# A change to a kernel

A Trainium2 kernel in Tile for eight cores. Each change is traced through the code before it is run; then its result is given, and at the end why.

## The inputs

From the reference program:

~~~python
D_MODEL = 1024
BATCH = 1
SEQ = 256
DEPTH = 4
N_MIXERS = 4
D_FF = 2816
EPS = 1e-6
MASK_VALUE = -1e30
DIL_PATTERNS = ((128, 1), (512, 4), (2048, 16))
N_GROUPS_A = len(DIL_PATTERNS)
HEADS_PER_GROUP = 8
HEAD_DIM_A = 64
ATTN_WIDTH = HEADS_PER_GROUP * HEAD_DIM_A
BAND_BLOCK = 64
CONV_WIDTH = 31
FOURIER_GROUPS = 4
FOURIER_GROUP_DIM = D_MODEL // FOURIER_GROUPS
GLA_HEADS = 4
GLA_DK = D_MODEL // 2
GLA_DV = D_MODEL
GLA_HEAD_K = GLA_DK // GLA_HEADS
GLA_HEAD_V = GLA_DV // GLA_HEADS
GLA_GATE_RANK = 16
GLA_TAU = 16.0
GLA_CHUNK = 64
N_ATTN_LAYERS = (DEPTH + 3) // 4
N_CONV_LAYERS = (DEPTH + 2) // 4
N_FOURIER_LAYERS = (DEPTH + 1) // 4
N_GLA_LAYERS = DEPTH // 4
kernel_name = "hybrid_interleaved_bidir_encoder"
F32 = jnp.float32
_drawn_inputs = setup_float32
def setup_float32(seed: int = 0) -> dict:
    key = jax.random.key(0)
    ks = iter(jax.random.split(key, 32))
    def nrm(shape, fan_in):
        return jax.random.normal(next(ks), shape, F32) * (fan_in ** -0.5)
    def gain(shape):
        return 1.0 + 0.02 * jax.random.normal(next(ks), shape, F32)
    def bias(shape, scale=0.02):
        return scale * jax.random.normal(next(ks), shape, F32)
    D = D_MODEL
    return {
        "x": jax.random.normal(next(ks), (BATCH, SEQ, D), F32),
        "norm_g": gain((DEPTH, 3, D)),
        "final_norm_g": gain((D,)),
        "ffn_w1": nrm((DEPTH, 2, D, D_FF), D),
        "ffn_w3": nrm((DEPTH, 2, D, D_FF), D),
        "ffn_w2": nrm((DEPTH, 2, D_FF, D), D_FF),
        "attn_w_qkv": nrm((N_ATTN_LAYERS, D, N_GROUPS_A * 3 * ATTN_WIDTH), D),
        "attn_w_o": nrm((N_ATTN_LAYERS, ATTN_WIDTH, D), ATTN_WIDTH),
        "conv_w_pw1": nrm((N_CONV_LAYERS, D, 2 * D), D),
        "conv_b_pw1": bias((N_CONV_LAYERS, 2 * D)),
        "conv_w_dw": nrm((N_CONV_LAYERS, CONV_WIDTH, D), CONV_WIDTH),
        "conv_b_dw": bias((N_CONV_LAYERS, D)),
        "conv_ln_g": gain((N_CONV_LAYERS, D)),
        "conv_ln_b": bias((N_CONV_LAYERS, D)),
        "conv_w_pw2": nrm((N_CONV_LAYERS, D, D), D),
        "conv_b_pw2": bias((N_CONV_LAYERS, D)),
        "fnet_w": nrm((N_FOURIER_LAYERS, D, D), D),
        "fnet_b": bias((N_FOURIER_LAYERS, D)),
        "gla_w_in": nrm((N_GLA_LAYERS, D, 2 * GLA_DK + 2 * GLA_DV), D),
        "gla_w_a1": nrm((N_GLA_LAYERS, 2, D, GLA_GATE_RANK), D),
        "gla_w_a2": nrm((N_GLA_LAYERS, 2, GLA_GATE_RANK, GLA_DK), GLA_GATE_RANK),
        "gla_b_a": bias((N_GLA_LAYERS, 2, GLA_DK), 0.1),
        "gla_norm_g": gain((N_GLA_LAYERS, GLA_DV)),
        "gla_w_o": nrm((N_GLA_LAYERS, GLA_DV, D), GLA_DV),
    }
def setup_float32(seed=0):
    import zlib
    import numpy as np
    out = dict(_drawn_inputs(seed))
    spreads = {}
    factors = {'final_norm_g': 2.773,
     'conv_b_pw1': 4.027,
     'conv_ln_g': 4.01,
     'conv_ln_b': 4.43,
     'conv_b_pw2': 2.822,
     'fnet_b': 3.279,
     'gla_b_a': 3.538,
     'gla_norm_g': 8.0}
    for name, (base, spread) in spreads.items():
        noise = np.random.default_rng([zlib.crc32(name.encode()), seed]).standard_normal(out[name].shape)
        drawn = base * np.exp(spread * noise) if base else spread * noise
        out[name] = __import__('jax').numpy.asarray(drawn.astype(out[name].dtype))
    for name, factor in factors.items():
        out[name] = (out[name] * factor).astype(out[name].dtype)
    return out
def setup_inputs():
    return {k: jnp.asarray(v).astype(jnp.bfloat16) for k, v in setup_float32(0).items()}
~~~

## The kernel

This version passes the check below. Parts that the changes do not touch are left out, as marked.

~~~python
import numpy as np
import ml_dtypes
from concourse import mybir
import concourse.bass as bass
BF = mybir.dt.bfloat16
F32 = mybir.dt.float32
U8 = mybir.dt.uint8
ACT = mybir.ActivationFunctionType
ALU = mybir.AluOpType
AX = mybir.AxisListType
GROUPS = [list(range(8))]
EPS = 1e-6
# ... lines 13 to 62 left out
    same = (j // 64) == (i // 64)
    return np.stack([same & (j <= i), same & (j > i)], axis=1).astype(np.uint8)
def kernel(tc, ins, outs):
    nc = tc.nc
    V, S, T, P, SP = nc.vector, nc.scalar, nc.tensor, nc.gpsimd, nc.sync
# ... lines 68 to 79 left out
    ):
        PB = {"up": 3, "y": 2, "m": 3}
        def bk(tag, name=None, dt=F32, n=512):
            return ps.tile([128, n], dt, tag=tag, bufs=PB[tag], name=name or tag)
# ... lines 84 to 86 left out
        def gate(inst, after):
            if after is not None:
                tc.add_manual_dep(
                    inst.ins, after.ins.name,
                    mybir.DependencyInfo(mybir.DependencyClass.Sync, mybir.DependencyReason.DATA),
                    reason="paced load")
        def load(dst, src, after=None):
            i = SP.dma_start(out=dst, in_=src)
            gate(i, after)
            return i
        mms, clock = [], [0.0]
        def MM(o, w, x, start, stop):
            m = T.matmul(o, w, x, start=start, stop=stop, skip_group_check=True)
            clock[0] += x.shape[-1] / 2000.0
            mms.append((clock[0], m))
            return m
# ... lines 103 to 113 left out
        def paced(pieces, lo=0.0, hi=0.95):
            cs = [cost(p[1]) for p in pieces]
            done, k = 0.0, 0
            for p, c in zip(pieces, cs):
# ... lines 118 to 121 left out
                load(p[0], p[1], mms[k][1])
            mms.clear()
            clock[0] = 0.0
        def warm(n):
            w = bk("m", "warm")
            for _ in range(n):
                T.matmul(w[:, 0:128], ones[:], ones[:], start=True, stop=True, skip_group_check=True)
        feed = []
        def drip(n, inst):
            for _ in range(min(n, len(feed))):
                p = feed.pop(0)
                load(p[0], p[1], inst)
        def follow(inst, first):
            tc.add_manual_dep(
                inst.ins, first.ins.name,
                mybir.DependencyInfo(mybir.DependencyClass.NoSync, mybir.DependencyReason.DATA),
                reason="send order")
        def now(pieces):
            for p in pieces:
                load(p[0], p[1])
        ident = wp.tile([128, 128], BF, name="ident")
        ones = wp.tile([128, 128], BF, name="ones")
        V.memset(ones[:], 1.0 / 1024)
        mones = wp.tile([128, 1], BF, name="mones")
        V.memset(mones[:], -1.0 / 1024)
        xs = wp.tile([128, 2, 1024], BF, name="xs", tag="sh1")
# ... lines 148 to 157 stand in the diff
            w1 = fw.tile([128, 8, 352], BF, name="w1")
            w3 = fw.tile([128, 8, 352], BF, name="w3")
            w2 = fw.tile([128, 3, 1024], BF, name="w2")
            s1 = ins["ffn_w1"][l, k].rearrange("(c p) f -> p c f", p=128)
            s3 = ins["ffn_w3"][l, k].rearrange("(c p) f -> p c f", p=128)
            ffw[n] = (w1, w3, w2)
            out = []
            for c in range(0, 8, 2):
                out.append((w1[:, c : c + 2], s1[:, c : c + 2]))
                out.append((w3[:, c : c + 2], s3[:, c : c + 2]))
            for c in range(3):
                r = min(128, 352 - c * 128)
# ... lines 170 to 176 stand in the diff
        load(vec1[0:12, :], ins["norm_g"].rearrange("l k (r p) -> r (l k) p", p=128)[bass.ds(pid, 1)][0])
        load(vec1[12:13, :], ins["final_norm_g"].rearrange("(r p) -> r p", p=128)[bass.ds(pid, 1)])
        vec2 = wp.tile([64, 128], BF, name="vec2")
        VO = {}
        def load_vecs():
            out = []
            r = 0
            def put(nm, n, src):
                nonlocal r
                VO[nm] = r
                out.append((vec2[r : r + n, :], src))
                r += n
            put("wdw", 31, ins["conv_w_dw"][0])
            bp = ins["conv_b_pw1"].rearrange("o (t r p) -> r (o t) p", t=2, p=128)
            put("bpw1", 2, bp[bass.ds(pid, 1)].rearrange("r t p -> (r t) p"))
            put("bdw", 1, ins["conv_b_dw"][:, :])
            put("lng", 1, ins["conv_ln_g"][:, :])
            put("lnb", 1, ins["conv_ln_b"][:, :])
            put("bpw2", 1, ins["conv_b_pw2"][:, :])
            put("fb", 1, ins["fnet_b"][:, :])
            put("ba", 2, ins["gla_b_a"][0])
            put("gn", 1, ins["gla_norm_g"][:, :])
            return out
        dist = wp.tile([128, 6, 256], BF, name="dist", tag="sh2")
        sdiag = wp.tile([128, 6, 128], BF, name="sdiag")
        wqkv = wp.tile([128, 8, 576], BF, name="wqkv", tag="sh3")
        wo = wp.tile([64, 1024], BF, name="wo", tag="sh4")
        def load_attn():
            out = []
            src = ins["attn_w_qkv"][0].rearrange("(c p) (t r d) -> r t p c d", p=128, r=8, d=64)
            order = [0, 3, 1, 4, 6, 7, 2, 5, 8]
            for n, t in enumerate(order):
                out.append((wqkv[:, :, n * 64 : n * 64 + 64], src[bass.ds(pid, 1), t][0]))
            for t in range(2):
                out.append((dist[:, t * 3 : t * 3 + 3, :], c_dist[:, t * 768 : t * 768 + 768].rearrange("p (a b) -> p a b", b=256)))
            out.append((wo[:], ins["attn_w_o"][0]))
# ... lines 213 to 215 left out
        def load_conv():
            out = []
            src = ins["conv_w_pw1"][0].rearrange("(c p) (t r d) -> r t p c d", p=128, r=8, d=128)
            for t in range(2):
                out.append((wpw1[:, :, t * 128 : t * 128 + 128], src[bass.ds(pid, 1), t][0]))
            src = ins["conv_w_pw2"][0].rearrange("(c p) d -> p c d", p=128)
# ... lines 222 to 226 left out
        def load_four():
            out = []
            src = ins["fnet_w"][0].rearrange("(c p) d -> p c d", p=128)
            for c in range(0, 8, 4):
                out.append((wf[:, c : c + 4], src[:, c : c + 4]))
# ... lines 232 to 235 left out
        gw = wp.tile([128, 8, 640], BF, name="gw", tag="sh3")
        ga1 = wp.tile([128, 8, 32], BF, name="ga1")
        ga2 = wp.tile([32, 256], BF, name="ga2")
        gwo = wp.tile([128, 1024], BF, name="gwo", tag="sh4")
        gmask = wp.tile([128, 2, 128], U8, name="gmask")
        def load_gla():
            out = []
            src = ins["gla_w_in"][0].rearrange("(c p) (r d) -> r p c d", p=128, d=128)
            idx = [head, head + 4, head * 2 + 8 + half, head * 2 + 9 - half, pid + 16]
            for n, t in enumerate(idx):
                for c in range(0, 8, 4):
                    out.append((gw[:, c : c + 4, n * 128 : n * 128 + 128], src[bass.ds(t, 1), :, c : c + 4][0]))
            for d in range(2):
                out.append((ga1[:, :, d * 16 : d * 16 + 16], ins["gla_w_a1"][0, d].rearrange("(c p) r -> p c r", p=128)))
                out.append((ga2[d * 16 : d * 16 + 16, d * 128 : d * 128 + 128], ins["gla_w_a2"][0, d]))
            out.append((gwo[:], ins["gla_w_o"][0]))
# ... lines 252 to 255 left out
        ones256 = wp.tile([128, 1], BF, name="ones256")
        V.memset(ones256[:], 1.0 / 256)
        mhalf = wp.tile([128, 2], F32, name="mhalf")
        V.memset(mhalf[:], -0.5)
        identf = wp.tile([128, 128], F32, name="identf")
        V.tensor_copy(identf[:], ident[:])
        HALF = range(2)
# ... lines 263 to 290 stand in the diff
            V.tensor_copy(gown[:, 0, :], pt[:, 0:13])
            V.tensor_scalar(gown[:, 1, :], pt[:, 0:13], 0.5, None, op0=ALU.mult)
            pt = bk("m", "xops", BF, 1024)
            for t in HALF:
                T.transpose(pt[:, t * 128 : t * 128 + 128], xo[:, t, :], ident[:])
            for t in HALF:
                h[t] = ac.tile([128, 128], F32, name=f"h{t}")
                V.tensor_copy(h[t][:], pt[:, t * 128 : t * 128 + 128])
        def own_g(n, half=0):
            return gown[:, half, n : n + 1]
        def rcol(parts):
            rc = ac.tile([128, 1], F32, name="rc", bufs=4)
            V.reduce_sum(rc[:], parts, AX.X)
            P.tensor_tensor(rc[:], rc[:], mhalf[:, 0:1], ALU.pow)
            return rc
        def brow(cols, name="rs", dt=F32):
            n = cols.shape[1]
            bp = bk("m", "bp")
            for i in range(n):
                MM(bp[:, i * 128 : i * 128 + 128], cols[:, i : i + 1].to_broadcast([128, 128]), identf[:], True, True)
# ... lines 311 to 317 stand in the diff
        def slot(part=2):
            if pending:
                for _ in range(part):
                    if next(pending[0], None) is None:
                        pending.clear()
                        break
        def scaled(base, gi):
            hp = ac.tile([128, 128], F32, name="hp", bufs=4)
            V.tensor_scalar(hp[:], base, own_g(gi), None, op0=ALU.mult)
            return hp
        def send_state(cc, t, src, scale, base, hp, gi, sems, dst, sqd):
            hg = ac.tile([128, 128], BF, name="hg", bufs=4)
            V.scalar_tensor_tensor(hg[:], src, own_g(gi, int(scale == 0.5)), hp[:], op0=ALU.mult, op1=ALU.add)
            hn = ac.tile([128, 128], F32, tag=f"h{t}", name=f"h{t}")
# ... lines 332 to 345 stand in the diff
            so = ac.tile([128, 1], F32, name="so", bufs=4)
            V.tensor_scalar(so[:], sp[:, 0:1], EPS / 8.0, None, op0=ALU.add)
            i2 = cc.remote_dma_broadcast_einops(sqd[:], so[:], remote_sem=sems[1], repeat="R p f -> S p (R f)")
            cc.wait_inc(sems[0], i1, acquire=[dst[:]])
            cc.wait_inc(sems[1], i2, acquire=[sqd[:]])
            h[t], hT[t], ssq[t] = hn, dst, sqd
        def out_tiles(t):
            dst = ac.tile([128, 8, 128], BF, tag=f"hT{t}", name=f"hT{t}")
            sqd = ac.tile([128, 8], F32, tag=f"ssq{t}", name=f"ssq{t}")
            return dst, sqd
        def evac(t, ys):
            y = ac.tile([128, 8, 128], BF, tag=f"ys{t}", name=f"ys{t}")
            V.tensor_copy(y[:, 0:4, :], ys[0][:].rearrange("p (c s) -> p c s", c=4))
            S.copy(y[:, 4:8, :], ys[1][:].rearrange("p (c s) -> p c s", c=4))
            return y
        def reduce_send(t, y, scale, gi):
            z = ac.tile([128, 8, 128], BF, tag=f"z{t}", name=f"z{t}")
            dst, sqd = out_tiles(t)
# ... lines 364 to 375 stand in the diff
        def direct_send(t, src, base, hp, gi):
            dst, sqd = out_tiles(t)
            with tc.collective(replica_groups=GROUPS, shared_outs=[dst[:], sqd[:]], sems=2, stream=f"s{t}") as cc:
                yield from send_state(cc, t, src, 1.0, base, hp, gi, cc.sems, dst, sqd)
        def out_mm(w, x):
            ys = [bk("y"), bk("y")]
            for d in range(8):
                MM(ys[d // 4][:, (d % 4) * 128 : (d % 4) * 128 + 128], w[:, d * 128 : d * 128 + 128], x, True, True)
            return ys
        def out_proj(t, ys, scale, gi, w0=14, w1=16):
            y = evac(t, ys)
            if t == 1:
                warm(w0)
                slot(1)
                warm(w1)
                slot()
            start(reduce_send(t, y, scale, gi))
        def ffn(gi, nl):
            w1, w3, w2 = ffw.pop(nl)
            def up_half(t, fi, cs):
                f0, fn = FT[fi]
                for c in cs:
                    MM(ups[fi][:fn, 0:128], w1[:, c, f0 : f0 + fn], hT[t][:, c, :], c == 0, c == 7)
                    MM(ups[fi][:fn, 128:256], w3[:, c, f0 : f0 + fn], hT[t][:, c, :], False, c == 7)
            def scale_up(fi):
                f0, fn = FT[fi]
                tt = ac.tile([128, 2, 128], BF, name="tt", bufs=4)
                V.tensor_tensor(tt[:fn], ups[fi][:fn, 0:256].rearrange("p (a s) -> p a s", a=2),
                                rs[:fn].to_broadcast([fn, 2, 128]), ALU.mult)
                sg = ac.tile([128, 128], BF, name="sg", bufs=4)
                S.activation(sg[:fn], tt[:fn, 0, :], ACT.Silu)
                return tt, sg
            def gate_up(fi, tt, sg):
                fn = FT[fi][1]
                V.tensor_tensor(act[:fn, fi, :], sg[:fn], tt[:fn, 1, :], ALU.mult)
            def down(fi):
                f0, fn = FT[fi]
                for d in range(8):
                    MM(ys[d // 4][:, (d % 4) * 128 : (d % 4) * 128 + 128], w2[:fn, fi, d * 128 : d * 128 + 128], act[:fn, fi, :],
                       fi == 0 and d % 4 == 0, fi == 2)
            for t in HALF:
# ... lines 417 to 428 stand in the diff
                gate_up(1, *s1)
                up_half(t, 2, range(4, 8))
                s2 = scale_up(2)
                ys = [bk("y"), bk("y")]
                down(0)
                slot()
                gate_up(2, *s2)
# ... lines 436 to 446 stand in the diff
                def sreg(t, o):
                    return sps[t][o // 2][:, (o % 2) * 256 : (o % 2) * 256 + 256]
                def put_bias(t):
                    for o, g in enumerate(GO):
                        for q in range(2):
                            MM(sreg(t, o), sdiag[:, g * 2 + q, :], dist[:, t * 3 + g, :], q == 0 and o != 1, False)
                qk = mp.tile([128, 4, 256], BF, name="qk", bufs=1)
                vs = mp.tile([128, 2, 192], BF, name="vs", bufs=1)
                def project(t):
                    put_bias(t)
                    s = slice(t * 128, t * 128 + 128)
                    rc = rcol(ssq[t][:])
                    ab = bk("m", "ab")
                    for c in range(8):
                        for i in range(2):
                            MM(ab[:, i * 128 : i * 128 + 128], wqkv[:, c, i * 128 : i * 128 + 128], hT[t][:, c, :], c == 0 and i == 0, c == 7)
                    cd = bk("m", "cd")
                    if t == 1:
                        for c in range(8):
                            for i in range(2):
                                MM(cd[:64, i * 128 : i * 128 + 128], wqkv[:, c, 256 + i * 64 : 320 + i * 64], hT[t][:, c, :], c == 0 and i == 0, c == 7)
                    rs = brow(rc[:])
                    r = rs[:, 0, :]
                    V.scalar_tensor_tensor(qk[:, 0, s], ab[:, 0:128], 0.125, r, op0=ALU.mult, op1=ALU.mult)
                    V.tensor_tensor(qk[:, 1, s], ab[:, 128:256], r, ALU.mult)
                    if t == 0:
                        slot(1)
                    else:
                        vals(t, rc)
                    if t == 0:
                      for c in range(8):
                        for i in range(2):
                            MM(cd[:64, i * 128 : i * 128 + 128], wqkv[:, c, 256 + i * 64 : 320 + i * 64], hT[t][:, c, :], c == 0 and i == 0, c == 7)
                    V.scalar_tensor_tensor(qk[:64, 2, s], cd[:64, 0:128], 0.125, r[:64], op0=ALU.mult, op1=ALU.mult)
                    V.tensor_tensor(qk[:64, 3, s], cd[:64, 128:256], r[:64], ALU.mult)
                    if t == 0:
                        slot()
                        vals(t, rc)
# ... lines 485 to 497 left out
                mx, pr, sm, dg, pT, tp, op, oT, ys = ([None, None] for _ in range(9))
# ... lines 499 to 504 left out
                for t in HALF:
                    pr[t] = mp.tile([128, 768], BF, name="pr")
                    sm[t] = mp.tile([128, 2], F32, name="smx")
# ... lines 508 to 545 left out
        def prep_vecs():
            pt = bk("m", "vps", BF, 1024)
# ... lines 548 to 561 left out
        def prep_four(units):
            for u in units:
                pt = bk("m", "abp")
# ... lines 565 to 571 left out
        def conv(gi):
            with tc.sbuf_pool(name="mp_conv", bufs=2, reuse_waits="tile") as mp:
                cv, zc, zq, zb, hb, zst, zT, var, ms = ([None, None] for _ in range(9))
                def glu(t):
                    rc = rcol(ssq[t][:])
                    up = bk("up", "cup")
# ... lines 578 to 595 left out
                def stats(t):
                    zst[t] = mp.tile([128, 8, 3], F32, name="zst")
                    with tc.collective(replica_groups=GROUPS, shared_outs=[zst[t][:]], sems=1, stream=f"s{t}") as cc:
# ... lines 599 to 602 left out
                        so = mp.tile([128, 3], F32, name="zso")
                        V.tensor_copy(so[:], st[:, 0:3])
                        i1 = cc.remote_dma_broadcast_einops(zst[t][:], so[:], remote_sem=cc.sems[0], repeat="R p f -> S p R f")
                        cc.wait_inc(cc.sems[0], i1, acquire=[zst[t][:]])
# ... lines 607 to 632 left out
                def gather(t, za):
                    with tc.collective(replica_groups=GROUPS, shared_outs=[zT[t][:]], sems=1, stream=f"s{t}") as cc:
                        i1 = cc.remote_dma_broadcast_einops(zT[t][:], za[:], remote_sem=cc.sems[0], repeat="R p f -> S p R f")
                        cc.wait_inc(cc.sems[0], i1, acquire=[zT[t][:]])
                    return cc.last_trigger
                def project(t):
                    pw = bk("up", "pw")
                    for c in range(8):
                        MM(pw[:, 0:128], wpw2[:, c, :], zT[t][:, c, :], c == 0, c == 7)
                    return direct_send(t, pw[:, 0:128], hb[t][:], hp[t], gi)
# ... lines 643 to 645 left out
                slot(1)
                warm(6)
                cv[0] = bk("y", "cv")
                taps(0, 0, 113, range(16), True)
                slot()
                taps(0, 0, 113, range(16, 31), True)
                glu(1)
                warm(10)
# ... lines 654 to 660 left out
                drip(2, stats(0))
# ... lines 662 to 665 left out
                drip(1, stats(1))
                prep_four(range(3, 4))
                warm(4)
                za = norm(0)
                drip(2, gather(0, za))
                hp[0] = scaled(hb[0][:], gi)
                prep_four(range(4, 6))
                warm(6)
                moments(1)
                center(1)
                warm(8)
# ... lines 677 to 683 stand in the diff
                t1 = gather(1, z1)
                follow(t1, t0)
                drip(2, t1)
# ... lines 687 to 693 stand in the diff
                vs = mp.tile([128, 2, 256], BF, name="fvs", bufs=1)
                hb, hp, rc, fo = ([None, None] for _ in range(4))
                for t in HALF:
                    rc[t] = rcol(ssq[t][:])
                    vp = bk("up", "fv")
                    for c in range(8):
                        MM(vp[:, 0:256], hT[t][:, c, :], wab[:, c, :], c == 0, c == 7)
                    if t == 0:
                        slot(1)
                        warm(14)
                        slot()
                        warm(16)
                    V.tensor_scalar(vs[:, t, :], vp[:, 0:256], rc[t][:], None, op0=ALU.mult)
                    hb[t] = mp.tile([128, 128], F32, name="hb2")
                    V.tensor_scalar(hb[t][:], h[t][:], vc("fb"), None, op0=ALU.add)
                    hp[t] = scaled(hb[t][:], gi)
                warm(10)
                sends = []
                for t in HALF:
                    fo[t] = bk("y", "fo")
                    for k in range(4):
                        st, cs = k // 2, k % 2
# ... lines 716 to 722 stand in the diff
                next(g)
                warm(8)
                pending.append(g)
        msk = wp.tile([128, 128], F32, name="msk")
        msx = wp.tile([128, 130], F32, name="msx")
        for m, c in ((msk, 64), (msx, 65)):
            V.memset(m[:], 1.0)
            V.memset(m[:].rearrange("p (n c) -> p n c", c=c)[:, :, 0:1], 0.0)
        def gla(gi):
            with tc.sbuf_pool(name="mp_gla", bufs=2, reuse_waits="tile") as mp:
                K16, QS = 1.0 / 16.0, 128.0 ** -0.5
                ops, vs, sr, ew, pm, ks, sm4, rc_, r_, lr_, qk_, zp_, rp_, vp_, qp_, sl_, rs_, cx, lx, qi = ([None, None] for _ in range(20))
                def nc4(x):
                    return x.rearrange("p (n c) -> p n c", c=64)
                def project(t):
                    rc = rc_[t]
                    lr = bk("m", "lr")
                    for c in range(8):
                        MM(lr[:32, 0:128], ga1[:, c, :], hT[t][:, c, :], c == 0, c == 7)
                    qp = bk("up", "qkp")
                    def some(cs):
                        for c in cs:
                            for i in range(2):
                                MM(qp[:, i * 128 : i * 128 + 128], gw[:, c, i * 128 : i * 128 + 128], hT[t][:, c, :], c == 0 and i == 0, c == 7)
                    some(range(4))
                    rs = brow(rc[:])
                    some(range(4, 6))
                    if t == 0:
                        slot(1)
                    rs_[t] = rs
                    r_[t] = r = rs[:, 0, :]
                    lrs = mp.tile([32, 128], BF, name="lrs")
                    V.tensor_tensor(lrs[:], lr[:32, 0:128], r[:32], ALU.mult)
                    zp_[t] = zp = bk("m", "zp")
                    for d in HALF:
                        MM(zp[:, d * 128 : d * 128 + 128], ga2[:, d * 128 : d * 128 + 128], lrs[:], True, True)
                    some(range(6, 8))
                    qp_[t] = qp
# ... lines 761 to 768 left out
                def gate(t):
                    rp = bk("up", "grp")
                    for c in range(8):
                        MM(rp[:, 0:128], gw[:, c, 512:640], hT[t][:, c, :], c == 0, c == 7)
                    rp_[t] = mp.tile([128, 128], F32, name="grr")
                    V.tensor_tensor(rp_[t][:], rp[:, 0:128], r_[t], ALU.mult)
# ... lines 775 to 842 left out
                def scores(t):
                    sp = bk("m", "gsp")
                    for d in HALF:
                        MM(sp[:, d * 128 : d * 128 + 128], ops[t][:, 1, d, :], ops[t][:, 0, d, :], True, True)
                    for d in HALF:
                        V.copy_predicated(pm[t][:], gmask[:, d, :], sp[:, d * 128 : d * 128 + 128])
                sb = mp.tile([128, 2, 3, 256], BF, name="gsb", bufs=1)
                us = {}
                def update(d, step):
                    nck = (step, 3 - step)[d]
                    t, r0 = nck // 2, (nck % 2) * 64
                    up = bk(("up", "y")[d], "gup")
                    MM(up[:, 0:256], ks[t][r0 : r0 + 64, d, :], vs[t][r0 : r0 + 64, :], True, True)
                    li = (nck % 2) * 64 + (63, 0)[d]
                    dst = sb[:, d, 0, :]
                    if step:
                        us[d, step] = mp.tile([128, 256], F32, name=f"gust{d}{step}", bufs=1)
                        dst = us[d, step][:]
                    S.activation(dst, up[:, 0:256], ACT.Copy, scale=ew[t][:, 0, d, li : li + 1])
                def state(d, step):
                    nck = (step, 3 - step)[d]
                    V.scalar_tensor_tensor(sb[:, d, step, :], sb[:, d, step - 1, :], sm4[nck // 2][:, d, nck % 2, 1:2], us[d, step][:], op0=ALU.mult, op1=ALU.add)
                def across(t):
                    qi[t] = mp.tile([128, 2, 2, 64], BF, name="gqi")
                    for d, nl in (((0, 1), (1, 0), (1, 1)), ((0, 0), (0, 1), (1, 0)))[t]:
                        V.tensor_scalar(qi[t][:, d, nl, :], ops[t][:, 0, d, nl * 64 : nl * 64 + 64], sm4[t][:, d, nl, 0:1], None, op0=ALU.mult)
                def values_out(t):
                    vs[t] = mp.tile([128, 256], BF, name="gvs")
                    S.activation(vs[t][:], vp_[t][:, 0:256], ACT.Copy, scale=rc_[t][:])
                S.preload_act_table_set("natural_log_exp_and_others")
                rc_[0] = rcol(ssq[0][:])
                gns = mp.tile([128, 1], F32, name="gns", bufs=1)
                V.tensor_scalar(gns[:], vc("gn"), QS, None, op0=ALU.mult)
                for t in HALF:
                    cx[t] = mp.tile([128, 2, 65], F32, name="gcx")
                    lx[t] = mp.tile([128, 2, 65], F32, name="glx")
                    V.memset(lx[t][:, :, 0:1], 0.0)
                    pm[t] = mp.tile([128, 128], BF, name="gpm")
# ... lines 881 to 899 stand in the diff
                queries(1)
                vp_[1] = values(1)
                keys(0)
                next(g0)
                d1 = decay(1, diffs(1, *l1))
                next(d1)
                next(d1)
                gate(1)
# ... lines 908 to 936 stand in the diff
                    op[t] = bk("up", "gop")
                    for hf in range(2):
                        MM(op[t][:, hf * 128 : hf * 128 + 128], vs[t][:, hf * 128 : hf * 128 + 128], pm[t][:], True, False)
                        mm = []
                        for nck in (2 * t, 2 * t + 1):
                            if nck > 0:
                                mm.append((0, nck - 1, nck % 2))
                            if nck < 3:
                                mm.append((1, 2 - nck, nck % 2))
                        for i, (d, step, nl) in enumerate(mm):
                            MM(op[t][:, hf * 128 + nl * 64 : hf * 128 + nl * 64 + 64], sb[:, d, step, hf * 128 : hf * 128 + 128],
                               qi[t][:, d, nl, :], False, i == len(mm) - 1 or mm[i + 1][2] != nl)
# ... lines 949 to 965 stand in the diff
                    MM(rb[:, 0:128], sob[:, t : t + 1].to_broadcast([128, 128]), identf[:], True, True)
                    og[t] = mp.tile([128, 128], BF, name="gog")
                    V.tensor_tensor(og[t][:], sr[t][:], rb[:, 0:128], ALU.mult)
# ... lines 969 to 975 stand in the diff
        paced(load_ffn(1) + load_vecs() + load_ffn(2)[:4], 0.0, 0.8)
        prep_vecs()
        ffn(3, 1)
        paced(ld[2][4:] + load_conv() + load_four()[:2])
        ffn(4, 2)
        paced(four[2:] + load_ffn(3)[:2])
        feed.extend(ld[3][2:] + load_ffn(4)[:4])
# ... lines 983 to 986 left out
        paced(feed + ld[4][2:] + load_ffn(5)[:4], 0.1)
        ffn(7, 4)
        paced(ld[5][4:] + load_ffn(6)[:4])
        feed.clear()
        feed.extend(ld[6][4:])
# ... lines 992 to 995 left out
        paced(feed + load_gla()[:4], 0.1)
        feed.clear()
        ffn(10, 6)
        paced(lg_[4:], 0.0)
        feed.extend(load_ffn(7))
# ... lines 1001 to 1010 stand in the diff
~~~

## The check

Each version is built for the chip and then run in the instruction-level simulator with its race detector on. The run must end, and the outputs must be finite and agree with the reference within bounds. A version can fail by a data race, a semaphore race, a deadlock, NaN or inf, wrong values, a read of memory that it has not written, or a refusal by the build. The simulator fills memory that was never written with NaN and refuses most reads of bytes that still belong to an earlier tile. Tile gives a tile its slot at its first write; tiles of one tag take their slots in the order in which the code first writes them, while other ready work may be reordered; a deadlock over slots is found when the kernel is built.

## Change 1, to the kernel above

~~~diff
--- before.py
+++ after.py
@@ -148,10 +148,10 @@
         vec0 = wp.tile([8, 128], BF, name="vec0")
         vec1 = wp.tile([16, 128], BF, name="vec1")
         xo = wp.tile([128, 2, 128], BF, name="xo")
+        load(xs[:, 0, :], ins["x"][0, 0:128, :])
+        S.dma_start(out=vec0[:], in_=ins["norm_g"][0, 0].rearrange("(c p) -> c p", p=128))
         S.dma_start(out=ident[:], in_=c_id[:, :])
-        S.dma_start(out=vec0[:], in_=ins["norm_g"][0, 0].rearrange("(c p) -> c p", p=128))
-        for t in range(2):
-            load(xs[:, t, :], ins["x"][0, t * 128 : t * 128 + 128, :])
+        S.preload_act_table_set("silu_and_others")
         ffw, ld, lg_, four = {}, {}, [], []
         def load_ffn(n):
             l, k = n // 2, n % 2
@@ -170,7 +170,9 @@
                 out.append((w2[:r, c, :], ins["ffn_w2"][l, k, c * 128 : c * 128 + r]))
             ld[n] = out
             return out
-        now(load_ffn(0))
+        now(load_ffn(0)[:8])
+        load(xs[:, 1, :], ins["x"][0, 128:256, :])
+        now(ld[0][8:])
         load(xo[:], ins["x"][0].rearrange("(t p) (r d) -> r p t d", p=128, d=128)[bass.ds(pid, 1)][0])
         slope = wp.tile([128, 6], F32, name="slope")
         load(slope[:], c_slope.rearrange("r p n -> r p n")[bass.ds(pid, 1)][0])
@@ -263,28 +265,23 @@
         gcol = wp.tile([128, 8], F32, name="gcol")
         gown = wp.tile([128, 2, 13], F32, name="gown")
         hT, ssq, h = [None, None], [None, None], [None, None]
-        def initial():
-            warm(34)
-            pt = bk("m", "gps", BF, 1024)
-            T.transpose(pt[:, 0:8], vec0[:], ident[0:8, 0:8])
-            V.tensor_copy(gcol[:], pt[:, 0:8])
-            for t in HALF:
-                hT[t] = ac.tile([128, 8, 128], BF, tag=f"hT{t}", name=f"hT{t}")
-                for c4 in range(2):
-                    pt = bk(("up", "y")[t], "xps", BF, 1024)
-                    for cc in range(4):
-                        c = c4 * 4 + cc
-                        T.transpose(pt[:, cc * 128 : cc * 128 + 128], xs[:, t, c * 128 : c * 128 + 128], ident[:])
-                    for cc in range(4):
-                        c = c4 * 4 + cc
-                        if t == 0 and cc % 2:
-                            S.activation(hT[t][:, c, :], pt[:, cc * 128 : cc * 128 + 128], ACT.Copy, scale=gcol[:, c : c + 1])
-                        else:
-                            V.tensor_scalar(hT[t][:, c, :], pt[:, cc * 128 : cc * 128 + 128], gcol[:, c : c + 1], None, op0=ALU.mult)
-                xq = ac.tile([128, 1024], BF, name="xq", bufs=1)
-                ssq[t] = ac.tile([128, 8], F32, tag=f"ssq{t}", name=f"ssq{t}")
-                V.memset(ssq[t][:], EPS / 7.0)
-                S.activation(xq[:], xs[:, t, :], ACT.Square, scale=1.0 / 32.0, accum_out=ssq[t][:, 0:1])
+        def initial(t):
+            hT[t] = ac.tile([128, 8, 128], BF, tag=f"hT{t}", name=f"hT{t}")
+            xq = ac.tile([128, 1024], BF, name="xq", bufs=1)
+            ssq[t] = ac.tile([128, 8], F32, tag=f"ssq{t}", name=f"ssq{t}")
+            V.memset(ssq[t][:], EPS / 7.0)
+            S.activation(xq[:], xs[:, t, :], ACT.Square, scale=1.0 / 32.0, accum_out=ssq[t][:, 0:1])
+            pts = [bk("y", "xps", BF, 1024) for _ in range(2)]
+            for c in range(8):
+                T.transpose(pts[c // 4][:, (c % 4) * 128 : (c % 4) * 128 + 128], xs[:, t, c * 128 : c * 128 + 128], ident[:])
+            if t == 0:
+                pt = bk("m", "gps", BF, 1024)
+                T.transpose(pt[:, 0:8], vec0[:], ident[0:8, 0:8])
+                V.tensor_copy(gcol[:], pt[:, 0:8])
+            for cc in range(4):
+                V.tensor_scalar(hT[t][:, cc, :], pts[0][:, cc * 128 : cc * 128 + 128], gcol[:, cc : cc + 1], None, op0=ALU.mult)
+                c = cc + 4
+                S.activation(hT[t][:, c, :], pts[1][:, cc * 128 : cc * 128 + 128], ACT.Copy, scale=gcol[:, c : c + 1])
         def own_state():
             pt = bk("m", "ops", BF, 1024)
             T.transpose(pt[:, 0:13], vec1[0:13, :], ident[0:13, 0:13])
@@ -311,7 +308,7 @@
             rs = ac.tile([128, n, 128], dt, name=name)
             S.copy(rs[:], bp[:, 0 : n * 128].rearrange("p (n s) -> p n s", n=n))
             return rs
-        pending, fillers, last_send = [], [], [None]
+        pending, fillers, sent = [], [], [None]
         def fill(n):
             for _ in range(min(n, len(fillers))):
                 fillers.pop(0)()
@@ -332,14 +329,8 @@
             V.scalar_tensor_tensor(hn[:], src, scale, base, op0=ALU.mult, op1=ALU.add)
             sq = ac.tile([128, 128], BF, name="sq", bufs=4)
             S.activation(sq[:], hn[:], ACT.Square)
-            src = hg
-            if gi == 12:
-                fp = bk("m", "fp", BF, 1024)
-                T.transpose(fp[:, 0:128], hg[:], ident[:])
-                src = ac.tile([128, 128], BF, name="hgT")
-                V.tensor_copy(src[:], fp[:, 0:128])
-            i1 = cc.remote_dma_broadcast_einops(dst[:], src[:], remote_sem=sems[0], repeat="R p f -> S p R f")
-            last_send[0] = cc.last_trigger
+            i1 = cc.remote_dma_broadcast_einops(dst[:], hg[:], remote_sem=sems[0], repeat="R p f -> S p R f")
+            sent[0] = cc.last_trigger
             yield 2
             sp = bk("m", "ss")
             MM(sp[:, 0:1], sq[:], ones[:, 0:1], True, True)
@@ -364,12 +355,43 @@
             with tc.collective(replica_groups=GROUPS, shared_outs=[z[:], dst[:], sqd[:]], sems=3, stream=f"s{t}") as cc:
                 inc = cc.remote_dma_broadcast_einops(z[:], y[:], remote_sem=cc.sems[0], rearrange="R p S f -> S p R f")
                 cc.wait_inc(cc.sems[0], inc, acquire=[z[:]])
+                if gi == 12:
+                    yield from last_send(cc, t, z, dst, sqd)
+                    return
                 hp = scaled(h[t][:], gi)
                 yield 1
                 sm = bk("m", "sm")
                 for r in range(8):
                     MM(sm[:, 0:128], ident[:], z[:, r, :], r == 0, r == 7)
                 yield from send_state(cc, t, sm[:, 0:128], scale, h[t][:], hp, gi, cc.sems[1:3], dst, sqd)
+        def last_send(cc, t, z, dst, sqd):
+            pt = bk("m", "hps")
+            MM(pt[:, 0:128], h[t][:], identf[:], True, True)
+            hr = ac.tile([128, 128], F32, name="hr")
+            S.copy(hr[:], pt[:, 0:128])
+            yield 1
+            sm = bk("m", "sm")
+            for r in range(8):
+                MM(sm[:, 0:128], z[:, r, :], ident[:], r == 0, r == 7)
+            hn = ac.tile([128, 128], F32, name="hnr")
+            V.scalar_tensor_tensor(hn[:], sm[:, 0:128], 0.5, hr[:], op0=ALU.mult, op1=ALU.add)
+            hg = ac.tile([128, 128], BF, name="hgr")
+            V.tensor_tensor(hg[:], hn[:], grow[:], ALU.mult)
+            sq = ac.tile([128, 128], BF, name="sq", bufs=4)
+            so = ac.tile([128, 1], F32, name="so", bufs=4)
+            S.activation(sq[:], hn[:], ACT.Square, scale=1.0 / 32.0, accum_out=so[:])
+            i1 = cc.remote_dma_broadcast_einops(dst[:], hg[:], remote_sem=cc.sems[1], repeat="R p f -> S p R f")
+            yield 2
+            V.tensor_scalar(so[:], so[:], EPS / 8.0, None, op0=ALU.add)
+            i2 = cc.remote_dma_broadcast_einops(sqd[:], so[:], remote_sem=cc.sems[2], repeat="R p f -> S p (R f)")
+            cc.wait_inc(cc.sems[1], i1, acquire=[dst[:]])
+            cc.wait_inc(cc.sems[2], i2, acquire=[sqd[:]])
+            hT[t], ssq[t] = dst, sqd
+        grow = wp.tile([128, 128], F32, name="grow")
+        def final_row():
+            pt = bk("m", "gps2")
+            MM(pt[:, 0:128], gown[:, 0, 12:13].to_broadcast([128, 128]), identf[:], True, True)
+            S.copy(grow[:], pt[:, 0:128])
         def start(gen):
             next(gen)
             pending.append(gen)
@@ -417,12 +439,15 @@
                 act = ac.tile([128, 3, 128], BF, name="act")
                 rc = rcol(ssq[t][:])
                 ups = [bk("up") for _ in range(3)]
-                up_half(t, 0, range(8))
-                up_half(t, 1, range(8))
+                if nl == 0 and t == 0:
+                    for c in range(8):
+                        up_half(t, 0, [c])
+                        up_half(t, 1, [c])
+                else:
+                    up_half(t, 0, range(8))
+                    up_half(t, 1, range(8))
                 rs = brow(rc[:])
                 s0, s1 = scale_up(0), scale_up(1)
-                if nl == 0 and t == 0:
-                    own_state()
                 up_half(t, 2, range(4))
                 slot(1)
                 gate_up(0, *s0)
@@ -436,11 +461,15 @@
                 fill(8)
                 down(1)
                 down(2)
+                if nl == 0 and t == 0:
+                    initial(1)
                 y = evac(t, ys)
+                if nl == 0 and t == 0:
+                    own_state()
+                start(reduce_send(t, y, 0.5, gi))
                 if nl == 0 and t == 0:
                     for q in range(6):
                         V.tensor_scalar(sdiag[:, q, :], ident[:], slope[:, q : q + 1], None, op0=ALU.mult)
-                start(reduce_send(t, y, 0.5, gi))
         def attention(gi):
             with tc.sbuf_pool(name="mp_attn", bufs=2, reuse_waits="tile") as mp:
                 sps = [[bk("up", "s00"), bk("up", "s01")], [bk("y", "s10"), bk("y", "s11")]]
@@ -677,7 +706,7 @@
                 prep_four(range(6, 8))
                 s0 = project(0)
                 next(s0)
-                t0 = last_send[0]
+                t0 = sent[0]
                 z1 = norm(1)
                 hp[1] = scaled(hb[1][:], gi)
                 next(s0, None)
@@ -687,7 +716,7 @@
                 warm(14)
                 s1 = project(1)
                 next(s1)
-                drip(2, last_send[0])
+                drip(2, sent[0])
                 pending.append(s1)
         def fourier(gi):
             with tc.sbuf_pool(name="mp_four", bufs=2, reuse_waits="tile") as mp:
@@ -716,7 +745,7 @@
                         MM(fo[t][:, 0:128], vs[:, st, cs * 128 : cs * 128 + 128], dft[:, 2 * cs, st, t * 128 : t * 128 + 128], k == 0, k == 3)
                 g = direct_send(0, fo[0][:, 0:128], hb[0][:], hp[0], gi)
                 next(g)
-                drip(1, last_send[0])
+                drip(1, sent[0])
                 warm(8)
                 next(g, None)
                 g = direct_send(1, fo[1][:, 0:128], hb[1][:], hp[1], gi)
@@ -881,19 +910,18 @@
                     V.memset(pm[t][:], 0.0)
                 project(0)
                 l0 = logs(0)
+                slot()
                 vp_[0] = values(0)
-                slot()
                 queries(0)
-                gate(0)
                 values_out(0)
                 g0, g1 = gate_act(0), gate_act(1)
                 lg0 = diffs(0, *l0)
-                warm(10)
                 rc_[1] = rcol(ssq[1][:])
                 d0 = decay(0, lg0)
                 next(d0)
+                project(1)
                 next(d0)
-                project(1)
+                gate(0)
                 next(d0)
                 l1 = logs(1)
                 next(d0)
@@ -908,29 +936,29 @@
                 next(d1)
                 next(d0)
                 scores(0)
-                warm(16)
+                warm(18)
                 values_out(1)
                 next(g0)
                 next(d1)
                 keys(1)
-                update(0, 0)
                 next(d1)
+                scores(1)
                 update(1, 0)
                 update(1, 1)
                 across(0)
+                across(1)
+                next(g0)
                 warm(4)
                 update(1, 2)
                 state(1, 1)
-                scores(1)
+                update(0, 0)
                 update(0, 1)
                 state(1, 2)
                 update(0, 2)
-                next(g0)
                 state(0, 1)
                 next(g1)
-                across(1)
                 state(0, 2)
-                next(g1)
+                final_row()
                 warm(10)
                 op, ro, og = [None, None], [None, None], [None, None]
                 def outputs(t):
@@ -949,17 +977,21 @@
                 outputs(0)
                 outputs(1)
                 so = bk("m", "gso")
+                o2 = [mp.tile([128, 2, 128], BF, name="go2") for _ in HALF]
                 for t in HALF:
-                    o2 = mp.tile([128, 2, 128], BF, name="go2")
-                    S.activation(o2[:], op[t][:, 0:256].rearrange("p (a s) -> p a s", a=2), ACT.Square)
+                    S.activation(o2[t][:], op[t][:, 0:256].rearrange("p (a s) -> p a s", a=2), ACT.Square)
+                warm(5)
+                for t in HALF:
                     for hf in range(2):
-                        MM(so[:, t : t + 1], o2[:, hf, :], ones256[:], hf == 0, hf == 1)
+                        MM(so[:, t : t + 1], o2[t][:, hf, :], ones256[:], hf == 0, hf == 1)
+                next(g1)
                 sob = mp.tile([128, 2], F32, name="gsob")
                 V.tensor_scalar(sob[:], so[:, 0:2], QS * QS, EPS, op0=ALU.mult, op1=ALU.add)
                 P.tensor_tensor(sob[:], sob[:], mhalf[:], ALU.pow)
                 next(g1)
                 for t in HALF:
                     V.tensor_tensor(sr[t][:], op[t][:, 0:128], sr[t][:], ALU.mult)
+                warm(3)
                 warm(8)
                 for t in HALF:
                     rb = bk("m", "grb")
@@ -969,7 +1001,8 @@
                 out_proj(0, out_mm(gwo, og[0][:]), 1.0, gi)
                 out_proj(1, out_mm(gwo, og[1][:]), 1.0, gi, 4, 14)
                 S.preload_act_table_set("silu_and_others")
-        initial()
+        warm(24)
+        initial(0)
         ffn(1, 0)
         paced(load_attn(), 0.0, 0.85)
         attention(2)
@@ -1001,10 +1034,12 @@
         gla(11)
         assert not feed
         ffn(12, 7)
+        warm(20)
+        slot(1)
         slot()
         fo = ac.tile([128, 2, 8, 128], BF, name="fo", bufs=1)
         for t in HALF:
             rc = rcol(ssq[t][:])
-            V.tensor_scalar(fo[:, t, 0:4, :], hT[t][:, 0:4, :], rc[:], None, op0=ALU.mult)
-            S.activation(fo[:, t, 4:8, :], hT[t][:, 4:8, :], ACT.Copy, scale=rc[:])
+            V.tensor_scalar(fo[:, t, 0:6, :], hT[t][:, 0:6, :], rc[:], None, op0=ALU.mult)
+            S.activation(fo[:, t, 6:8, :], hT[t][:, 6:8, :], ACT.Copy, scale=rc[:])
             SP.dma_start(out=out[0, t * 128 : t * 128 + 128, :], in_=fo[:, t].rearrange("p r d -> p (r d)"))
~~~

### Trace

1. The hunks, in order.
- Loads: `xs` half 0, `vec0`, then `ident`; a Silu table preload; `xs` half 1 goes between the w1/w3 pieces and the w2 pieces.
- `initial(t)`: one half per call, PSUM tag "y" (two tiles), "m" for the gains.
- `last_send` list renamed `sent`; the `gi == 12` transpose leaves `send_state`; a new generator `last_send`, plus `grow` and `final_row`.
- `ffn`: the layer-0 up loops interleave; `initial(1)` and `own_state()` move around `evac`; `sdiag` follows `start`.
- `conv`, `fourier`: the rename only.
- `gla`: `slot`, `gate(0)`, `project(1)`, `scores(1)`, `across(1)`, `update(0, 0)` and the `next(g0)`/`next(g1)` calls move; both `go2` tiles are made ahead of the loops.
- Tail: `warm(24)`, `initial(0)`; at the end `warm(20)`, an added `slot(1)`, and a 6/2 split of the output.

2. Loads. `now(load_ffn(0)[:8])` evaluates the call, which sets `ld[0]`. The list holds 4 x 2 = 8 pieces of w1/w3 and then three of w2, so `ld[0][8:]` is exactly w2. Nothing is loaded twice or dropped. Tile orders each DMA before its readers, so `ident` arriving last costs only a delay.

3. `initial(0)`. Each `pts` tile is [128, 1024] bf16, 2 KiB, one bank; columns 0:512 receive four transposes and all are written before being read. `gcol` is written inside `if t == 0` before the first `V.tensor_scalar` reads it, and call 1 reuses it. `ssq[t]` is set to EPS/7 in all eight columns and column 0 is then overwritten by `accum_out`: the sum is the mean plus EPS, as before. VectorE reads bank `pts[0]` and ScalarE bank `pts[1]`, so they do not share a bank.

4. `initial(1)` is called after `down(2)` and before `evac(t, ys)`. Tag "y" has two buffers, both held by `ys`. Does this close a circle? The transposes into `pts` need both `ys` slots released. Release needs the two reads of `evac`: `V.tensor_copy(y[:, 0:4, :], ...)` and `S.copy(y[:, 4:8, :], ...)`. Those need only the completed `down` matmuls and the tile `y`. They are written later in the code than `V.tensor_scalar(hT[1]...)`, which waits for `pts`. Strict code order on VectorE would therefore hang. But Tile may schedule ready work ahead of work whose slot or input is missing, and first writes within one tag keep code order. `ys` was first written before `pts`, and `evac` first-writes no "y" tile. So `evac` is ready, passes ahead, frees both slots, and the transposes follow.

5. Does anything else enter that chain? `xq` has `bufs=1`; its first use ended with the Square of half 0. `hT1` and `ssq1` get their first tiles here, and `ffn` reads them only in its t = 1 trip. `xs` (tag "sh1") now lives a little longer, which only delays the next sh1 tile.

6. `own_state()` runs before `start(reduce_send(...))`. The first `next` reaches `hp = scaled(h[t][:], gi)`, which needs `h[0]` and `gown`; both are written by then. `sdiag` is first read in `attention(2)`, after the move.

7. Interleaved up loops. For c = 0: `ups[0]` columns 0:128 with start True, then 128:256 with start False; the same for `ups[1]`. Each is a separate bank, and the Trainium skill's PSUM page says a starting matmul clears the written bits of the whole bank, so the False one overwrites at c = 0 and adds for c = 1 to 7. Values are unchanged.

8. `last_send` arithmetic. `MM(pt[:, 0:128], h[t][:], identf[:], ...)` gives h transposed, [s, d], in fp32. `z[:, r, :]` as stationary with `ident` moving gives the transpose of each z_r, accumulated for r = 0 to 7 with start only at 0. `hn` = 0.5 * sum + hr, and `scale` at this call is 0.5. `grow` comes from a broadcast stationary: out[m, n] = sum over k of g[k] * I[k, n] = g[n], the right gain along the free dimension. The Square with scale 1/32 sums hn²/1024 over d, equal to the old matmul with 1/1024 ones. Adding EPS/8 on eight cores sums to EPS. The payload layout [s, d] matches the former transposed `hgT`.

9. Its operands: each VectorE instruction has at most one PSUM input (`sm`), and no GpSimd instruction touches PSUM. `so` is written by ScalarE, then altered in place by VectorE, then sent; Tile tracks all three. Semaphores: `sems=3`; index 0 for z, 1 for dst, 2 for sqd, each with one send and one wait. The `return` leaves through the `with`.

10. Generator steps. `last_send` yields once before the sum and once after the first send, as the old path did. In `ffn(12, 7)` the t = 0 generator gets `slot(1)` and then `slot()` during t = 1, which finishes it and clears `pending`. At the tail `slot(1)` reaches `yield 2`, and `slot()` ends it. So `hT[1]` and `ssq[1]` are set before the final loop. Columns 0:6 and 6:8 cover all eight.

11. `grow` is written by `final_row()` in `gla(11)` before `ffn(12, 7)`; `gown` column 12 comes from `vec1` row 12. Tag "m" takes one short-lived tile.

12. `gla`. `rc_[1]` precedes `project(1)`, and `slot()` still precedes the read of `ssq[1]`. `gate(0)` now follows the creation of `g0`, but a generator body runs at its first `next(g0)`, which comes after `keys(0)`. Calls to `g1` remain three: one before `final_row`, two around `sob`. `scores(1)` and `across(1)` follow the last printed `next(d1)`. The bodies of `decay`, `keys`, `values` and `gate_act` are left out, so their slots cannot be counted. In the printed bodies `grp` is read at once and freed.

13. `update(0, 0)` writes `sb[:, 0, 0, :]` before `state(0, 1)` reads it; `us[0, 1]` and `us[0, 2]` precede their states. `go2` takes two slots of a `bufs=2` pool. In `so`, the start for t = 1 clears only bits, so column 0 keeps its finished sum.

14. The rename covers each printed user, and nothing printed subscripts `last_send` any more. SBUF growth is a few tiles of 512 bytes or less per partition, and the total cannot be formed.

15. Forecast: no fault follows from the printed lines. The riskiest new access is the first write of `pts` in `initial(1)` while `ys` holds both "y" slots; the line that closes it is `y = evac(t, ys)`, whose reads are ready and depend on no later "y" tile. The remaining doubt is the slot order in `gla` behind unseen lines.

Verdict before the run: it passes the check (chance of passing: 82 in 100).

### Result

The version deadlocked.

~~~text
concourse.bass_interp.DeadlockException: Deadlock detected!
Tile xps_335 (needed by I-337, InstMatmult from kernel.py::276) is waiting for a slot of tag 'y' of pool 'ps' (bufs=2); all of that tag's slots are held by y_303, y_304.
If the tiles on a line above must be live at the same time, raise bufs= for their tag or give some of them another tag.
Core 0, ins I-338, InstMatmult from kernel.py::276 deadlocked waiting for instruction I-337, InstMatmult from kernel.py::276 to start in instruction I-338
Core 0, ins I-339, InstMatmult from kernel.py::276 deadlocked waiting for instruction I-338, InstMatmult from kernel.py::276 to start in instruction I-339
Core 0, ins I-342, InstMatmult from kernel.py::276 deadlocked waiting for instruction I-341, InstMatmult from kernels/tile_own_2
~~~

## Trying a fix

The message names `xps_335`, first written by I-337, a transpose at line 276 in `initial`. Its "y" tag has two buffers, held by `y_303` and `y_304`, the `ys` pair of the first `ffn` trip. Change 1 calls `initial(1)` after `down(2)` but before `y = evac(t, ys)`, the last readers of that pair. The code thus asks for a third "y" slot ahead of the reads that free one. I-338, I-339 and I-342 only wait behind earlier transposes; the last line is cut. Step 4 saw this circle and wrongly relied on `evac` passing ahead. A repair must put both `evac` reads before the first `xps` write. Swapping the calls does so without a bank more or a new tag, and `initial(1)` still precedes `own_state()` and the send. No other printed place allocates "y" across unread `ys`.

~~~diff
--- before.py
+++ after.py
@@ -462,8 +462,7 @@
                 down(1)
                 down(2)
+                y = evac(t, ys)
                 if nl == 0 and t == 0:
                     initial(1)
-                y = evac(t, ys)
-                if nl == 0 and t == 0:
                     own_state()
                 start(reduce_send(t, y, 0.5, gi))
~~~

After the swap both reads of `ys` precede the `xps` tiles, and the reads in `initial(1)` precede the next `ys`, so tag "y" never needs a third slot. `hT[1]`, `ssq[1]` and `h[0]` are still set before use, and no space is added. The main doubt is a second deadlock in `gla`, where `project(1)` now follows one `next(d0)` and left-out bodies may hold "m" or "up" slots. The printed tiles fit, so a pass is likelier. Chance of passing: 82 in 100.

The patched version passed the check.

The run confirms that the swap removes the deadlock and that no second fault shows under this check, the doubtful order in `gla` included; the patched version was not run on a chip. It does not settle how Tile had ordered the two copies of `evac`. The word "must" in the attempt was too strict: the message itself also names more `bufs` or another tag as ways out; the swap is the one that needs neither. The patch cures the fault for the check. It gives up only the placing of `initial(1)` ahead of `evac`: half 1's transposes stay behind the reads of `ys`.

## Why change 1 failed

A tag's tiles that are live together must fit its `bufs`, and while all its slots are held, a request for one should not stand in the code ahead of the reads that free one. The count comes from `PB = {"up": 3, "y": 2, "m": 3}`: two tiles of `ys` and two of `pts` make four requests on two slots.

Here the later reads could not go first: the kernel's `tc.manual_schedule` lists PE, Activation and DVE, and each of these engines issues its instructions in the order written. So the copies of `evac` stayed behind the reads of `pts` on their engines; the message prints the holders, not those copies.

Before change 1, `initial()` ran wholly before the first `ffn`, so its "y" tiles never met `ys`. In the new code `initial(0)` keeps that protection.

On a chip. The build stops while the instructions are being ordered, so no program exists and nothing reaches a chip.

The trace in hindsight. Step 4 went wrong. It found the exact place, saw that strict code order would hang, and then closed the question with "So `evac` is ready, passes ahead, frees both slots". That took the reads as free to be reordered, while `tc.manual_schedule` keeps the written order on VectorE and ScalarE. No printed line orders `evac` before the transposes in the failing version; the patched version does so by the order of its calls.

The printed lines sufficed for the warning: the two buffers of "y", two `ys` tiles unread after `down(2)`, two `pts` tiles requested next, and `y = evac(t, ys)` only after `initial(1)`. Step 15 repeated the same closure as its decisive line and moved the remaining doubt to `gla`, where the run of the patched version showed no fault. Step 3 was right for half 0, where no `ys` exists yet.

To carry over. When a change moves a block that takes tiles of a tag into the span between another tile's last write and the reads that free it, count that tag's live tiles against `bufs` in code order. Do not count on Tile's reordering to run the later reads first.
